# A change to a kernel

A Trainium2 kernel in Tile. Each change is traced through the code before it is run; then its result is given, and at the end why.

## The reference

~~~python
import math
import jax, jax.numpy as jnp
from jax import lax
import numpy as np
D_MODEL = 1024
BATCH = 1
SEQ = 2048
DEPTH = 1
GLA_HEADS = 4
GLA_DK = 64
GLA_DV = 128
GLA_QK_WIDTH = GLA_HEADS * GLA_DK
GLA_WIDTH = GLA_HEADS * GLA_DV
GATE_RANK = 16
GATE_NORMALIZER = 16.0
CHUNK = 64
CONV_WIDTH = D_MODEL // 2
CONV_GROUPS = 8
CONV_K = 3
MIX_WIDTH = GLA_WIDTH + CONV_WIDTH
D_FF = int(math.ceil(8 * D_MODEL / 3 / 256) * 256)
NORM_EPS = 1e-6
COL_Q = GLA_QK_WIDTH
COL_K = GLA_QK_WIDTH
COL_V = GLA_WIDTH
COL_G = GLA_WIDTH
COL_A = GATE_RANK
COL_CB = CONV_WIDTH
COL_CC = CONV_WIDTH
COL_CH = CONV_WIDTH
IN_COLS = COL_Q + COL_K + COL_V + COL_G + COL_A + COL_CB + COL_CC + COL_CH
kernel_name = "hymba_gla_shortconv_block"
def rmsnorm(x, g):
    xf = x.astype(jnp.float32)
    y = xf * lax.rsqrt(jnp.mean(xf * xf, axis=-1, keepdims=True) + NORM_EPS)
    return (y * g.astype(jnp.float32)).astype(x.dtype)
def gla_chunked(q, k, v, log_a):
    bsz, seq, heads, dk = q.shape
    dv = v.shape[-1]
    n_chunks = seq // CHUNK
    def to_chunks(t):
        return t.astype(jnp.float32).reshape(bsz, n_chunks, CHUNK, heads, t.shape[-1]).transpose(1, 0, 3, 2, 4)
    q, k, v, log_a = to_chunks(q), to_chunks(k), to_chunks(v), to_chunks(log_a)
    b = jnp.cumsum(log_a, axis=-2)
    b_last = b[..., -1:, :]
    q_i = q * jnp.exp(b)
    k_i = k * jnp.exp(-b)
    k_s = k * jnp.exp(b_last - b)
    causal = jnp.tril(jnp.ones((CHUNK, CHUNK), dtype=bool))
    scores = jnp.einsum('nbhck,nbhsk->nbhcs', q_i, k_i)
    scores = jnp.where(causal, scores, 0.0)
    o_intra = jnp.einsum('nbhcs,nbhsv->nbhcv', scores, v)
    chunk_kv = jnp.einsum('nbhsk,nbhsv->nbhkv', k_s, v)
    chunk_decay = jnp.exp(b_last[..., 0, :])
    def step(state, inp):
        dec, kv_c = inp
        return dec[..., None] * state + kv_c, state
    state0 = jnp.zeros((bsz, heads, dk, dv), jnp.float32)
    _, state_prev = lax.scan(step, state0, (chunk_decay, chunk_kv))
    o_inter = jnp.einsum('nbhck,nbhkv->nbhcv', q_i, state_prev)
    o = o_intra + o_inter
    return o.transpose(1, 0, 3, 2, 4).reshape(bsz, seq, heads, dv)
def causal_depthwise_conv(u, w):
    seq = u.shape[1]
    u_pad = jnp.pad(u, ((0, 0), (CONV_K - 1, 0), (0, 0)))
    y = w[0] * u_pad[:, 0:seq]
    for j in range(1, CONV_K):
        y = y + w[j] * u_pad[:, j:j + seq]
    return y
def setup_inputs(seed: int = 0) -> dict:
    key = jax.random.key(seed)
    ks = jax.random.split(key, 16)
    f32 = jnp.float32
    n = lambda k, shape, scale: (jax.random.normal(k, shape, f32) * scale)
    return {
        "x": n(ks[0], (BATCH, SEQ, D_MODEL), 1.0),
        "norm1_g": 1.0 + n(ks[1], (DEPTH, D_MODEL), 0.02),
        "w_in": n(ks[2], (DEPTH, D_MODEL, IN_COLS), D_MODEL ** -0.5),
        "w_gate_up": n(ks[3], (DEPTH, GATE_RANK, GLA_QK_WIDTH), GATE_RANK ** -0.5),
        "b_gate": n(ks[4], (DEPTH, GLA_QK_WIDTH), 0.01),
        "gla_norm_g": 1.0 + n(ks[5], (DEPTH, GLA_DV), 0.02),
        "conv_w": n(ks[6], (DEPTH, CONV_K, CONV_WIDTH), CONV_K ** -0.5),
        "w_out": n(ks[7], (DEPTH, MIX_WIDTH, D_MODEL), MIX_WIDTH ** -0.5),
        "norm2_g": 1.0 + n(ks[8], (DEPTH, D_MODEL), 0.02),
        "w_ffn_gate": n(ks[9], (DEPTH, D_MODEL, D_FF), D_MODEL ** -0.5),
        "w_ffn_up": n(ks[10], (DEPTH, D_MODEL, D_FF), D_MODEL ** -0.5),
        "w_ffn_down": n(ks[11], (DEPTH, D_FF, D_MODEL), D_FF ** -0.5),
        "norm_f_g": 1.0 + n(ks[12], (D_MODEL,), 0.02),
    }
def reference(x, norm1_g, w_in, w_gate_up, b_gate, gla_norm_g, conv_w, w_out,
              norm2_g, w_ffn_gate, w_ffn_up, w_ffn_down, norm_f_g):
    bsz, seq, _ = x.shape
    splits = np.cumsum([COL_Q, COL_K, COL_V, COL_G, COL_A, COL_CB, COL_CC])
    for l in range(DEPTH):
        h = rmsnorm(x, norm1_g[l])
        proj = h @ w_in[l]
        p_q, p_k, p_v, p_g, p_a, c_b, c_c, c_h = jnp.split(proj, splits, axis=-1)
        q = p_q.reshape(bsz, seq, GLA_HEADS, GLA_DK) * (GLA_DK ** -0.5)
        k = p_k.reshape(bsz, seq, GLA_HEADS, GLA_DK)
        v = p_v.reshape(bsz, seq, GLA_HEADS, GLA_DV)
        gate_logits = (p_a @ w_gate_up[l] + b_gate[l]).astype(jnp.float32)
        log_a = (jax.nn.log_sigmoid(gate_logits) / GATE_NORMALIZER).reshape(bsz, seq, GLA_HEADS, GLA_DK)
        o = gla_chunked(q, k, v, log_a)
        o = rmsnorm(o, gla_norm_g[l]).astype(x.dtype)
        o = o * jax.nn.silu(p_g.reshape(bsz, seq, GLA_HEADS, GLA_DV))
        o_gla = o.reshape(bsz, seq, GLA_WIDTH)
        u = c_c * c_h
        o_conv = c_b * causal_depthwise_conv(u, conv_w[l])
        mixed = jnp.concatenate([o_gla, o_conv], axis=-1) @ w_out[l]
        x = x + mixed
        h2 = rmsnorm(x, norm2_g[l])
        ffn = (jax.nn.silu(h2 @ w_ffn_gate[l]) * (h2 @ w_ffn_up[l])) @ w_ffn_down[l]
        x = x + ffn
    return rmsnorm(x, norm_f_g)
_drawn_inputs = setup_inputs
def setup_inputs(seed=0):
    import zlib
    import numpy as np
    out = dict(_drawn_inputs(seed))
    spreads = {}
    factors = {'b_gate': 8.0, 'gla_norm_g': 6.834, 'norm2_g': 4.98, 'norm_f_g': 2.887}
    for name, (base, spread) in spreads.items():
        noise = np.random.default_rng([zlib.crc32(name.encode()), seed]).standard_normal(out[name].shape)
        drawn = base * np.exp(spread * noise) if base else spread * noise
        out[name] = __import__('jax').numpy.asarray(drawn.astype(out[name].dtype))
    for name, factor in factors.items():
        out[name] = (out[name] * factor).astype(out[name].dtype)
    return out
~~~

## The kernel

This version passes the check below. Parts that the changes do not touch are left out, as marked.

~~~python
from contextlib import ExitStack, contextmanager
from collections import deque
from functools import partial
from itertools import chain
import concourse.bass as bass
import concourse.tile as tile
from concourse import mybir
from concourse._compat import with_exitstack
from concourse.masks import make_identity
F32 = mybir.dt.float32
F32R = mybir.dt.float32r
U32 = mybir.dt.uint32
# ... lines 13 to 16 left out
DRAM = bass.MemoryType.DRAM
P = 128
D = 1024
SEQ = 2048
PB = 512
NB = SEQ // PB
KD = D // P
PT = PB // P
HEADS = 4
# ... lines 26 to 32 left out
PRODUCTS = [
    ("A11", "B11"), ("S1", "T1"), ("S2", "T2"), ("A12", "B21"),
    ("S3", "T3"), ("S4", "B22"), ("A22", "T4"),
]
LATER = ("B21", "T3", "B22", "T4")
WHOLE = ("T3", "B22", "T4")
# ... lines 39 to 41 left out
def tile_hymba_block(ctx, tc, x, xt, win, wa, wgu, wout, wffn, wdown, wdown_first, small, out):
    nc = tc.nc
    act, dve, pool, pe = nc.scalar, nc.vector, nc.gpsimd, nc.tensor
    def pool_of(name, bufs, **kw):
        return ctx.enter_context(tc.tile_pool(name=name, bufs=bufs, **kw))
# ... lines 47 to 50 left out
    tp = pool_of("tp", 9)
    tiny = pool_of("tiny", 2)
    ps = pool_of("ps", 8, space=PSUM)
    dram = pool_of("dram", 1, space=DRAM)
    mixing = ExitStack()
    mixer = mixing.enter_context(tc.tile_pool(name="mixer", bufs=1))
    mtiny = mixing.enter_context(tc.tile_pool(name="mtiny", bufs=2))
    bx = [mixing.enter_context(tc.tile_pool(name="bx", bufs=11)), None]
# ... lines 59 to 78 left out
    scores = mixer.tile([P, HEADS, P], F32, name="scores")
# ... lines 80 to 84 left out
    def scratch(name, n):
        return [
            [dram.tile([P, PB], F32, name=f"{name}{b}_{i}") for i in range(n)] for b in range(NB)
        ]
    def made_ahead(name, n):
        return dram.tile([P, PB] if n in WHOLE else [P, 2, PB], F32, name=name)
    s_kq, s_d, s_v, s_g = scratch("sk", 4), scratch("sd", 2), scratch("sv", 4), scratch("sg", 4)
    s_x1 = scratch("sx", KD)
    parts = [[], [], [2], [2]]
    s_mix = scratch("sm", 4)
    s_pair = {
# ... lines 96 to 101 stand in the diff
            for k in range(4)
        ]
        for n in ("T1", "T2", "T3", "T4")
    }
    s_act = [
        [
            {
                n: made_ahead(f"sa{half}_{m}_{n}", n)
                for n in ("B11", "B12", "B21", "B22", "T1", "T2", "T3", "T4")
            }
            for m in range(NF // 2)
        ]
        for half in range(2)
    ]
    s_h2 = {n: [dram.tile([P, PB], F32, name=f"sf{n}_{k}") for k in range(4)] for n in LATER}
# ... lines 117 to 126 left out
    def tt(name):
        return tp.tile([P, PB], F32, name=name, tag="t")
    def bt(name, shape=(P, PB)):
        return bx[0].tile(list(shape), F32, name=name, tag="b")
    def load(dst, src):
        return nc.sync.dma_start(dst, src)
    def store(dst, src):
        return nc.sync.dma_start(dst, src)
    last_hi, last_lo, raw_loads, last_exp = [], [], [], []
    last_out = []
    unit_splits, unsplit, held, last_plus, with_marks = [], [], [], [], []
    all_plus = []
    @contextmanager
    def behind(marks):
        with ExitStack() as stack:
            for m in marks:
                stack.enter_context(tc.issue_after(m.ins))
            yield
    tails, late, ordered = {}, [], []
    def queued(eng, issue):
        with behind([tails[eng]] if eng in tails else []):
            tails[eng] = issue()
        return tails[eng]
    def catch_up():
        while late:
            last_lo[:] = [queued(dve, late.pop(0))]
    def split_in_order(src, hi, lo, gain=None):
        scale = 1.0 if gain is None else gain
        last_hi[:] = [queued(act, lambda: act.activation(hi, src, AF.Copy, scale=scale))]
        catch_up()
        top = hi.bitcast(F32)
        if gain is None:
            late.append(lambda: dve.tensor_tensor(lo, src, top, ALU.subtract))
        else:
            late.append(
                lambda: dve.scalar_tensor_tensor(lo, src, gain, top, ALU.mult, ALU.subtract)
            )
    def split(src, hi, lo):
        if ordered:
            return split_in_order(src, hi, lo)
        last_hi[:] = [act.activation(hi, src, AF.Copy)]
        last_lo[:] = [dve.tensor_tensor(lo, src, hi.bitcast(F32), ALU.subtract)]
        return last_lo[0]
# ... lines 170 to 174 left out
    def newton(y, v, l, y0):
        dve.tensor_tensor(l, y0, y0, ALU.mult)
        dve.scalar_tensor_tensor(l, l, -0.5, v, ALU.mult, ALU.mult)
        dve.scalar_tensor_tensor(y, l, 1.5, y0, ALU.add, ALU.mult)
    def column_rstd(ssq, n, rb=None):
        rb = ssq if rb is None else rb
        tot = bank("tot")
        pe.matmul(tot[:], ones[:], ssq[:], start=True, stop=True)
        finish_rstd(rb, tot, n)
        return rb
    def position_rstd(n, rbs, *sums):
        s, rb = bank("rs"), bank("rb_ps")
        tot, v, l = [s[:, i * PT : (i + 1) * PT] for i in range(3)]
        y = tiny.tile([P, PT], F32, name="py", tag="py")[:]
        for t in range(PT):
            for i, ssq in enumerate(sums):
# ... lines 191 to 194 left out
        dve.tensor_scalar(v, tot, 1.0 / n, EPS, ALU.mult, ALU.add)
        rsqrt_by_exponent(v, l, y)
        rep = bt("rep", (P, PT, P))
        last_rep[:] = [
            dve.tensor_copy(rep[:], y.rearrange("p (t c) -> p t c", c=1).to_broadcast([P, PT, P]))
        ]
        yield
        for t in range(PT):
            pe.transpose(rb[:, t * P : (t + 1) * P], rep[:, t, :], ident[:])
        rbs.append(rb)
    def rsqrt_by_exponent(v, l, y):
        li = l.bitcast(I32)
        dve.tensor_scalar(li, v.bitcast(I32), 1, None, ALU.arith_shift_right)
        dve.tensor_scalar(y.bitcast(I32), li, -1, 0x5F3759DF, ALU.mult, ALU.add)
        for _ in range(3):
            dve.tensor_tensor(l, v, y, ALU.mult)
            dve.scalar_tensor_tensor(l, l, -0.5, y, ALU.mult, ALU.mult)
            dve.scalar_tensor_tensor(y, l, 1.5, y, ALU.add, ALU.mult)
    last_rep = []
    def finish_rstd(v, tot, n, rb=None):
        l, y0 = bt("l"), bt("y0")
        act.activation(l[:], tot[:], AF.Ln, bias=eps[:], scale=1.0 / n)
        last_exp[:] = [act.activation(y0[:], l[:], AF.Exp, scale=-0.5)]
# ... lines 218 to 224 stand in the diff
                next(background[0])
                return
            except StopIteration:
                background.pop(0)
    def tick():
        pace[0] += 1
        if ordered:
            return
        if pace[0] % 2 == 0 or hurry:
            step()
            if steady and pace[0] % 4 == 0:
# ... lines 236 to 243 stand in the diff
        for other in others:
            for _ in other:
                yield
                if next(one, True) is None:
                    yield
        yield from one
    def unhurried():
        hurry.clear()
        steady.append(True)
        yield
    def pause(n):
        for _ in range(n):
            yield
    def hastened(steps, n):
        hasty.append(True)
        for i, _ in enumerate(steps):
# ... lines 260 to 265 stand in the diff
        with_marks.clear()
        steady.clear()
    def drain_background(until=lambda: False):
        while background and not until():
            step()
    def split_op(src):
        o = opp.tile([P, 2, PB], F32R, name="op", tag="op")
        split(src, o[:, 0, :], o[:, 1, :])
        return o
    def no_operands():
        return {b: [] for _, b in PRODUCTS}
    def combine(src, g, rb, put):
        order = [kj for k in range(4) for kj in ((k, 0), (k, 1), (k + 4, 1), (k + 4, 0))]
        ahead, made = deque(), deque()
        def fetch():
            if order:
                k, j = order.pop(0)
                h = bt("h")
                load(h[:], src(k, j))
                ahead.append((k, j, h))
        def quad():
            k, j, h = ahead.popleft()
            fetch()
            with behind(last_plus if with_marks else []):
                return scaled(col(g + k), rb[j], h)
        def keep(*args):
            made.append(args)
            if not with_marks:
                put(*made.popleft())
        def kept():
            while made:
                with behind(last_out + last_plus):
                    put(*made.popleft())
        def subtract(y, a, b):
            with behind(last_plus if with_marks else []):
                dve.tensor_tensor(y, a, b, ALU.subtract)
        fetch()
        fetch()
        for k in range(4):
            kept()
            b11 = quad()
            keep("B11", k, b11)
            yield
            kept()
            b12, t1 = quad(), bt("t1")
            subtract(t1[:], b12[:], b11[:])
            keep("T1", k, t1)
            yield
            kept()
            b22 = quad()
            subtract(t1[:], b22[:], t1[:])
            keep("T2", k, t1)
            yield
            kept()
            subtract(b12[:], b22[:], b12[:])
            keep("T3", k, b12)
            yield
            kept()
            b21 = quad()
            keep("B21", k, b21)
            yield
            kept()
            subtract(t1[:], b21[:], t1[:])
            keep("T4", k, t1)
            yield
            kept()
            keep("B22", k, b22)
# ... lines 333 to 335 left out
    def weight_quarter(src):
        n = src.shape[-1] if len(src.shape) == 2 else PB
        if halves:
            h = halves.pop()
        else:
            h = wqp.tile([P, 2, PB], F32R, name="wq", tag="wq")
            if n == PB // 2:
                halves.append(h[:, :, n:])
            h = h[:, :, 0:n]
        hi, lo = h[:, 0, :], h[:, 1, :]
        if len(src.shape) == 3:
            hi, lo = [y.rearrange("p (k c) -> p k c", c=P) for y in (hi, lo)]
        split(src, hi, lo)
        catch_up()
        return h
    def raw_weights(src):
# ... lines 352 to 354 left out
        raw_loads.append(load(raw, src))
        return raw
    def unit_weights(src, raw=None, between=()):
        between = iter(between)
        def others():
            for job in next(between, ()):
                job()
        s1 = rawp.tile([P, PB], F32, name="s1", tag="s1", bufs=1)
        if src is None:
            a11, a12, a22, a21 = raw
            s1 = s1.rearrange("p (k c) -> p k c", c=P)
        else:
            raw = raw_weights(src) if raw is None else raw
# ... lines 368 to 375 left out
        mix(s1, a21, a22, ALU.add)
        mix(a21, a11, a21, ALU.subtract)
        mix(a11, s1, a11, ALU.subtract)
# ... lines 379 to 386 left out
        mix(a12, a12, a11, ALU.subtract)
# ... lines 388 to 390 left out
        halves.clear()
        return w
    def weights_in_step(src, w, after):
        raw = raw_weights(src)
        a11, a12, a22, a21 = [raw[:, i, :] for i in range(4)]
        s1 = rawp.tile([P, PB], F32, name="s1", tag="s1", bufs=1)[:]
        w["A11"] = weight_quarter(a11)
        with behind([all_plus[-after]]):
            dve.tensor_tensor(s1, a21, a22, ALU.add)
            dve.tensor_tensor(a21, a11, a21, ALU.subtract)
            dve.tensor_tensor(a11, s1, a11, ALU.subtract)
# ... lines 402 to 404 left out
        with behind(last_out + last_plus):
            w["S3"] = weight_quarter(a21)
            dve.tensor_tensor(a12, a12, a11, ALU.subtract)
        yield
        with behind(last_out + last_plus):
            w["S4"] = weight_quarter(a12)
        yield
        with behind(last_out + last_plus):
# ... lines 413 to 422 left out
    def unit(src, ops, into=None, onto=None, raw=None, between=(), rest=None, after=None, midway=None):
# ... lines 424 to 434 left out
        def mul(i, o=None):
            first = o is None
# ... lines 437 to 509 left out
    def row_stats(b):
        ssq = mtiny.tile([P, PT, 2], F32, name="ssq", tag="ssq")
        def fetch(t):
            xs = [bt("xn") for _ in range(2)]
            for e, xn in enumerate(xs):
                r0 = b * PB + t * P
                load(xn[:], x[r0 : r0 + P, e * PB : (e + 1) * PB])
            return xs
# ... lines 518 to 542 left out
    def opening():
# ... lines 544 to 551 left out
            squares[b] = mtiny.tile([P, PT, 2], F32, name="ssq", tag="ssq")
# ... lines 553 to 648 left out
        def turn(rep, mark):
            rb = bank("rb_ps")
            with behind([mark]):
                for t in range(PT):
                    done = pe.transpose(rb[:, t * P : (t + 1) * P], rep[:, t, :], ident[:])
# ... lines 654 to 663 left out
        ops = no_operands()
# ... lines 665 to 675 left out
        def made(n):
# ... lines 677 to 698 left out
        for _ in range(12):
            pe.matmul(warm[:, 0:P], ones[:], ones[:], start=True, stop=True)
        turned(0)
        for _ in range(9):
# ... lines 703 to 732 left out
        rb_ps, done = turn(rep, mark)
# ... lines 734 to 762 left out
        rb1, done = turn(rep, mark)
# ... lines 764 to 791 left out
        for _ in gates:
            pass
        catch_up()
        steps = gate(0, ops, mark)
# ... lines 796 to 809 left out
    def scaled(g, rb, h, into=None):
        y = h if into is None else into
        dve.scalar_tensor_tensor(y[:], h[:], g, rb[:], ALU.mult, ALU.mult)
        return y
    def gate_weights():
        raw = bt("wa", (P, KD, 32))
        load(raw[:], wa)
# ... lines 817 to 819 left out
        with behind(unit_splits):
            split(r0, top[:, :, 2, :], top[:, :, 3, :])
            split(r0, top[:, :, 4, :], top[:, :, 5, :])
            split(r1, low[:, :, 2, :], low[:, :, 3, :])
        yield
    def h1_ahead():
        def put(n, k, h):
            if n in WHOLE:
                store(s_h1[n][k][:], h[:])
                return
            hi, lo = [bx[0].tile([P, PB], F32R, name=e, tag="b") for e in ("hi", "lo")]
            split(h[:], hi[:], lo[:])
            for e, y in enumerate((hi, lo)):
                store(s_h1[n][k][:, e, :], y[:].bitcast(F32))
        for b in (2, 3):
            rb = []
            yield from rows_rstd(squares[b][:, :, 0], rb)
            rbs[b] = rb[0]
        yield from combine(lambda k, j: xt[2 + j, :, k, :], C_G1, (rbs[2], rbs[3]), put)
    def load_pairs(src):
        ops = no_operands()
        for _, n in PRODUCTS:
# ... lines 842 to 845 left out
    def load_undivided(src):
        o = opp.tile([P, 2, PB], F32R, name="op", tag="op")
        load(o[:, 1, :].bitcast(F32), src[:])
        return o
    def load_whole(src):
        o = load_undivided(src)
        split(o[:, 1, :].bitcast(F32), o[:, 0, :], o[:, 1, :])
        return o
    def load_pair(src):
        o = opp.tile([P, 2, PB], F32R, name="op", tag="op")
        load(o[:].bitcast(F32), src[:])
        return o
    def second_factor():
# ... lines 859 to 862 left out
        dve.tensor_tensor(
            wgu_sb[low, :], factor[low, 0:256], wgu_sb[low, :].bitcast(F32), ALU.subtract
        )
    def gate(half, ops, mark=None):
        a = bank("a_ps")
        names = "B11", "T1", "B21", "B22"
        with behind([mark] if mark else []):
            for n in names:
                for k in range(4):
                    q = {"B11": 3 * k + 1, "T1": 3 * k, "B21": 2 * k + 13, "B22": 2 * k + 12}[n]
                    w = wa_sb[:, 32 * q : 32 * q + P]
                    for e in range(2):
                        pe.matmul(
                            a[:], w, ops[n][k][:, e, :],
                            start=(n, k, e) == ("B11", 0, 0),
                            stop=n == "B22" and k == 3 and e == 1, skip_group_check=True,
                        )
        if mark:
            yield
        stacks = []
        if half == 0:
            second_factor()
        for j in range(2):
            stack = bx[0].tile([96, PB], F32R, name="a_sb", tag="b")
            r, low = [slice(32 * n, 32 * n + 32) for n in (j, 1 - j)]
            with behind(held):
                act.activation(stack[r, :], a[r, :], AF.Copy)
                act.activation(stack[64:96, :], a[r, :], AF.Copy)
                dve.tensor_tensor(stack[low, :], a[r, :], stack[r, :].bitcast(F32), ALU.subtract)
            stacks.append(stack)
        yield
        for j in range(2):
            small = decays[2 * half + j] = [
                mtiny.tile([P, 2, PT], F32, name=n, tag=n, bufs=4) for n in ("em", "dn", "el")
            ]
            for i in range(2):
                z = bank("z")
                pe.matmul(
                    z[:], wgu_sb[:, i * P : (i + 1) * P], stacks[j][:], start=True, stop=True
                )
                forget_gate(2 * half + j, i, z, *small)
                yield
    def forget_gate(b, i, z, em, dn, el):
        bg = col(C_BG + i)
        t1, t2 = bt("g1"), bt("g2")
        act.activation(t1[:], z[:], AF.Abs, bias=bg)
        act.activation(t2[:], z[:], AF.Relu, bias=minus_bg[:, i : i + 1], scale=-1.0)
        act.activation(t1[:], t1[:], AF.Exp, scale=-1.0)
        act.activation(t1[:], t1[:], AF.Ln, bias=one_t)
        dve.scalar_tensor_tensor(t2[:], t2[:], -1.0, t1[:], ALU.mult, ALU.subtract)
        for t in range(PT):
            s = slice(t * P, (t + 1) * P)
            dve.tensor_tensor_scan(t1[:, s], ones[:], t2[:, s], 0.0, ALU.mult, ALU.add)
        bs = t1.rearrange("p (a b) -> p a b", b=P)
        dd = t2.rearrange("p (a b) -> p a b", b=P)
        act.activation(em[:, i, :], bs[:, :, 63], AF.Exp, scale=1.0 / 16.0)
        dve.tensor_tensor(dd, bs, bs[:, :, 63:64].to_broadcast([P, PT, P]), ALU.subtract)
        act.activation(el[:, i, :], dd[:, :, P - 1], AF.Exp, scale=1.0 / 16.0)
        dve.tensor_tensor(dn[:, i, :], em[:, i, :], el[:, i, :], ALU.mult)
        store(s_d[b][i][:], t2[:])
    def in_proj(half, ops, raw=None, between=(), rest=None):
# ... lines 924 to 929 left out
        for dst, i0 in ((s_kq, 0), (s_kq, 2), (s_v, 0), (s_v, 2)):
            if half == 0 and dst is s_kq:
                continue
            for r, j, c, p in next(units):
                store(dst[2 * half + j][i0 + r][:], settled(c, p)[:])
        for i0 in (0, 2):
            for r, j, c, p in next(units):
                store(s_g[2 * half + j][i0 + r][:], silu(c, p)[:])
        if half:
            background.append(hastened(gla_half(half), 12))
        for i0 in (0, 2):
            cc = {(r, j): settled(c, p) for r, j, c, p in next(units)}
            ch = {(r, j): c for r, j, c, _ in next(units)}
            for r in range(2):
                i = i0 + r
                left = halo[:, i, :]
                for j in range(2):
                    s = tp.tile([P, PB + 2], F32, name="u", tag="t")
                    dve.tensor_tensor(s[:, 2:], ch[r, j][:], cc[r, j][:], ALU.mult)
                    act.activation(s[:, 0:2], left, AF.Copy)
                    left = s[:, PB : PB + 2]
                    y = cc[r, j]
                    act.activation(y[:], s[:, 0:PB], AF.Copy, scale=col(C_CW + i))
                    for n in (1, 2):
                        dve.scalar_tensor_tensor(
                            y[:], s[:, n : n + PB], col(C_CW + 4 * n + i), y[:], ALU.mult, ALU.add
                        )
                if half == 0:
                    act.activation(halo[:, i, :], left, AF.Copy)
            made = {}
# ... lines 960 to 970 stand in the diff
            tables = act.preload_act_table_set("natural_log_exp_and_others")
        fetched = gla_fetch(*chunks[0])
        yield
        if half:
            yield
        with tc.issue_after(tables.ins):
            cur = gla_scaled(*fetched)
        yield
        o = None
        for n, (b, t) in enumerate(chunks):
            s = gla_scores(b, t, *cur)
            yield
            if n + 1 < len(chunks):
# ... lines 984 to 989 stand in the diff
            yield
        yield from gla_finish(b, t, *o)
        done.add((b, t))
        yield
    decays = {}
    done = set()
    def gla_fetch(b, t):
        s = slice(t * P, (t + 1) * P)
        kq, e, vt, g = [bt(n, (P, 4, P)) for n in ("kq", "ee", "vt", "gt")]
        for dst, src in ((kq, s_kq[b]), (e[:, 2:4, :], s_d[b]), (vt, s_v[b]), (g, s_g[b])):
            for i, r in enumerate(src):
                load(dst[:, i, :], r[:, s])
# ... lines 1002 to 1010 left out
    def gla_scores(b, t, kq, kt, v, g):
# ... lines 1012 to 1022 left out
        v_ps = ps.tile([P, HEADS, P], F32, name="v_ps", tag="mm")
        for h in range(HEADS):
# ... lines 1025 to 1032 left out
    def gla_outputs(b, t, kq, kt, v, g):
        first = b == 0 and t == 0
        _, dn, el = decays[b]
        o = [ps.tile([P, 2, P], F32, name="o_ps", tag="mm") for _ in range(2)]
        for i in range(2):
            for e in range(2):
                h = 2 * i + e
                pe.matmul(
                    o[e][:, i, :], scores[:, h, :], v[:, h, :], start=i == 0, stop=first,
                    skip_group_check=True,
                )
        for i in range(0 if first else 2):
# ... lines 1045 to 1050 left out
        if b < NB - 1 or t < PT - 1:
# ... lines 1052 to 1058 left out
            for i in range(2):
                last = el[:, i, t : t + 1]
                if first:
                    dve.tensor_scalar(state[i][:], kv[:, i, :], last, None, ALU.mult)
                else:
                    kvs = mtiny.tile([P, P], F32, name="kvs", tag="kvs", bufs=1)
                    dve.tensor_scalar(kvs[:], kv[:, i, :], last, None, ALU.mult)
                    dve.scalar_tensor_tensor(
                        state[i][:], state[i][:], dn[:, i, t : t + 1], kvs[:], ALU.mult, ALU.add
                    )
        ssq, l, y0 = [mtiny.tile([P, HEADS], F32, name=n, tag=n) for n in ("hsq", "hl", "hy")]
        sq = mtiny.tile([P, P], F32, name="sq", tag="rep")
        for h in range(HEADS):
# ... lines 1072 to 1074 left out
        dve.tensor_scalar(ssq[:], ssq[:], 1.0 / P, EPS, ALU.mult, ALU.add)
        rsqrt(ssq[:], ssq[:], l[:], y0[:])
        osb = bt("osb", (P, HEADS, P))
# ... lines 1078 to 1084 left out
    def gla_finish(b, t, osb, g):
        ot = ps.tile([P, HEADS, P], F32, name="ot", tag="mm")
        for h in range(HEADS):
# ... lines 1088 to 1090 left out
        if b < 2:
            store(s_gla[b][:, :, t * P : (t + 1) * P], osb[:])
            return
        with behind(last_out + last_plus):
            split(osb[:], g[:].bitcast(F32R), osb[:].bitcast(F32R))
        for e, y in enumerate((g, osb)):
            store(s_gla[b][:, :, e, t * P : (t + 1) * P], y[:])
    def plain_weights(src, n):
        raw = rawp.tile([P, 4, PB], F32, name="raw", tag="raw")
        load(raw[:, 0:n, :], src)
        for i in (n // 2 + i if i < n // 2 else i - n // 2 for i in range(n)):
            h = weight_quarter(raw[:, i, :])
            for k in range(4):
                yield h[:, 0, k * P : (k + 1) * P], h[:, 1, k * P : (k + 1) * P]
    def sum_squares(ssq, y, first):
        if first:
            act.activation(ssq[:], y, AF.Square)
        else:
# ... lines 1109 to 1166 stand in the diff
            ops[n] = [(load_pair if paired else load_undivided)(p) for p in src[n]]
            if not paired:
                undivided[n] = ops[n]
        return ops
    def residual(d0):
        y = {}
        for i, (r, j) in enumerate(((0, 0), (1, 1), (0, 1), (1, 0))):
            if d0 or i > 1:
# ... lines 1175 to 1181 stand in the diff
        def fetch(d0):
            onto[d0] = residual(d0)
        ssq = [
            tiny.tile([P, PB], F32, name=f"ssx{j}", tag=f"ssx{j}", bufs=1) for j in range(2)
        ]
        for d0 in range(0, KD, 2):
            raw = raw_weights(wout[d0 // 2]).rearrange("p a (b e c) -> p (a b) e c", e=2, c=P)
            quads = [raw[:, 4 * h : 4 * h + 4, e, :] for e, h in ((0, 1), (0, 0), (1, 0), (1, 1))]
            more = partial(fetch, d0 + 2) if d0 + 2 < KD else None
# ... lines 1191 to 1204 stand in the diff
        ssq, half = [], 1
        ws = chain.from_iterable(plain_weights(wout[u], 4) for u in range(4))
        for d0 in range(0, KD, 2):
            o = {(e, j): bank() for e in range(2) for j in range(2)}
            for n, k in enumerate(LATE_HEADS):
                for e in range(2):
                    wh, wl = next(ws)
                    for j in range(2):
                        m = ops[k][j]
                        pe.matmul(o[e, j][:], wh, m[:, 0, :], start=n == 0, stop=False)
                        pe.matmul(o[e, j][:], wh, m[:, 1, :], start=False, stop=False)
# ... lines 1216 to 1219 left out
                if n == 3:
                    ys = {}
                    for e in range(2):
                        for j in range(2):
                            ys[e, j] = tt("y")
                            load(ys[e, j][:], xt[2 * half + j, :, d0 + e, :])
                for _ in range(1 if d0 == KD - 2 else 2):
                    next(rest if d0 == KD - 2 else ahead, None)
                tick()
            if d0 == 0:
                ssq += [
                    tiny.tile([P, PB], F32, name=f"ssx{j}", tag=f"ssx{j}", bufs=1)
                    for j in range(2)
                ]
            for e in range(2):
                for j in range(2):
                    b, dt = 2 * half + j, d0 + e
                    y = ys[e, j]
                    dve.tensor_tensor(y[:], y[:], o[e, j][:], ALU.add)
                    store(s_x1[b][dt][:], y[:])
                    sum_squares(ssq[j], y[:], dt == 0)
        return ssq
    def h2_first(ssq, ops):
        for _ in range(6):
            yield
        rb = []
        for j in range(2):
            rb.append(tiny.tile([P, PB], F32, name="rb2", tag="rb"))
            column_rstd(ssq[j], D, rb[j])
# ... lines 1249 to 1251 left out
        def put(n, k, h):
            if n in LATER:
                store(s_h2[n][k][:], h[:])
            else:
                ops[n].append(split_op(h[:]))
        yield from combine(lambda k, j: s_x1[j][k][:], C_G2, rb, put)
    def h2_rest(ops):
        hs = deque()
        order = [(n, k) for n in LATER[:-1] for k in range(4)]
        def fetch():
            if order:
                n, k = order.pop(0)
                h = bt("h")
                load(h[:], s_h2[n][k][:])
                hs.append((n, h))
        for _ in range(4):
            fetch()
        while hs:
            for _ in range(2):
                n, h = hs.popleft()
                ops[n].append(split_op(h[:]))
                fetch()
            yield
        for k in range(4):
            o = opp.tile([P, 2, PB], F32R, name="op", tag="op")
            whole = o[:, 1, :].bitcast(F32)
            load(whole, s_h2[LATER[-1]][k][:])
            ops[LATER[-1]].append(o)
            unsplit.append((whole, o))
    def h2_ahead(ssq):
        rb = []
        for j in range(2):
            yield
            yield from position_rstd(D, rb, ssq[j])
            yield
        def put(n, k, h):
            if n in WHOLE:
                store(s_h2p[n][k][:], h[:])
            else:
                store_split(s_h2p[n][k], h)
        yield from combine(lambda k, j: s_x1[2 + j][k][:], C_G2, rb, put)
    def load_h2():
        ops, loads = no_operands(), raw_loads[-2]
        for _, n in PRODUCTS:
            for k in range(4):
                with tc.issue_after(loads.ins):
                    o = (load_whole if n in WHOLE else load_pair)(s_h2p[n][k])
                ops[n].append(o)
        return ops
    def ffn_up(half, ops):
        for m in range(NF // 2):
            first = half == 1 and m == 0
            us = unit(wffn[2 * m], ops, after=3 if first else None)
            sg = {(r, j): silu(c, p) for r, j, c, p in us}
            for r, j, c, _ in unit(wffn[2 * m + 1], ops, after=2 if first else None):
                s = sg[r, j]
                dve.tensor_tensor(s[:], c[:], s[:], ALU.mult)
            b11, b12, b21, b22 = [sg[r, j] for r in range(2) for j in range(2)]
            t1, t2, t3, t4 = [bt(n) for n in ("t1", "t2", "t3", "t4")]
            for y, p, q in ((t1, b12, b11), (t2, b22, t1), (t3, b22, b12), (t4, b21, t2)):
                dve.tensor_tensor(y[:], p[:], q[:], ALU.subtract)
            values = [("B11", b11), ("B21", b21), ("B22", b22)]
            if half == 1 and m >= LAST_GROUP:
                values.append(("B12", b12))
            values += [("T1", t1), ("T2", t2), ("T3", t3), ("T4", t4)]
            background.insert(0, split_later(s_act[half][m], values))
    def split_later(dst, values):
        for n, y in values:
            if n in WHOLE:
                store(dst[n][:], y[:])
        for n, y in values:
            if n not in WHOLE:
                store_split(dst[n], y)
                yield
    def store_split(dst, y):
        o = bx[1].tile([P, 2, PB], F32R, name="so", tag="so")
        split(y[:], o[:, 0, :], o[:, 1, :])
        store(dst[:], o[:].bitcast(F32))
    def act_op(half, m, n):
        return (load_whole if n in WHOLE else load_pair)(s_act[half][m][n])
    def ffn_down(half):
        y, early = {}, {}
        def group_op(m, n):
            return early.pop((m, n)) if (m, n) in early else act_op(half, m, n)
        for u, m0 in enumerate(GROUPS):
# ... lines 1337 to 1347 left out
            if last and half:
                begun = set()
                ssq = [
                    tiny.tile([P, PB], F32, name=f"ssx{j}", tag=f"ssx{j}", bufs=1) for j in range(2)
                ]
            for d0 in range(0, KD, 2):
# ... lines 1354 to 1387 left out
    def finish_later(half):
        for j in range(2):
            ssq = tiny.tile([P, PB], F32, name="ssx0", tag="ssx0", bufs=1)
# ... lines 1391 to 1396 left out
            rb = []
# ... lines 1398 to 1404 left out
    def last_unit(src, ops, b12, y, ssq):
# ... lines 1406 to 1421 left out
        def add_up(part, q, first=True, last=True):
            _, c0, n = parts[part]
            if first:
                totals[part] = bank("rs")
            tot = totals[part]
            with behind([order[pe]]):
                for t in range(n // P):
                    c = c0 + t * P
                    order[pe] = pe.matmul(
                        tot[:, t : t + 1], q[:, c : c + P], one_t,
                        start=first and t == 0, stop=last, skip_group_check=True,
                    )
        def factors(part, *between):
            n = parts[part][2] // P
            tot = totals[part]
            v, y0 = [tiny.tile([P, PT], F32, name="py", tag="py")[:, 0:n] for _ in range(2)]
            l = tot[:, PT : PT + n]
            between = iter(between)
            then(dve, lambda: dve.tensor_scalar(v, tot[:, 0:n], 1.0 / D, EPS, ALU.mult, ALU.add))
# ... lines 1441 to 1446 left out
            then(dve, lambda: dve.scalar_tensor_tensor(v, l, 1.5, y0, ALU.add, ALU.mult))
            rep = reps[part] = bt("rep", (P, PT, P))
# ... lines 1449 to 1453 left out
        def spread(part, copied=True):
            rb = rbs[part] = bank("rb_ps")
            j, _, n = parts[part]
            with behind([order[pe]]):
                for t in range(n // P):
                    order[pe] = pe.transpose(
                        rb[:, t * P : (t + 1) * P], reps[part][:, t, :], ident[:]
# ... lines 1461 to 1467 left out
        def scale(part, d, eng, queue):
            j, _, n = parts[part]
            by = rbs[part][:, 0:n] if eng is dve else copies[part]
            yy = y[d, j][:, sl(part)]
            then(eng, lambda: eng.tensor_tensor(yy, yy, by, ALU.mult))
            with behind([order[act]] if queue is nc.scalar else []):
                queue.dma_start(out[2 + j, :, d, sl(part)], yy)
        def columns_of(part, r, mid=None):
            j, _, n = parts[part]
            o = bank()
            for i in range(2):
                p = columns[j][i]
                if i and mid is not None:
                    mid()
                with behind([order[pe]] if pe in order else []):
                    for k in range(len(b12)):
                        cs = slice(k * P, (k + 1) * P)
                        wq = w[2 * r + i]
                        for wi, xi in ((0, 0), (0, 1), (1, 0)):
                            order[pe] = pe.matmul(
                                o[:, 0:n], wq[:, wi, cs], p[k][:, xi, sl(part)],
                                start=i == 0 and k == 0 and wi + xi == 0,
                                stop=i == 1 and k == len(b12) - 1 and wi == 1,
# ... lines 1491 to 1493 left out
        def taken(part, r, o):
# ... lines 1495 to 1498 left out
            then(dve, lambda: dve.tensor_tensor(yy, o[:, 0:n], yy, ALU.add))
# ... lines 1500 to 1502 left out
        def summed(part, r, eng):
            j, _, n = parts[part]
            s = sl(part)
            then(
                eng,
                lambda: eng.tensor_tensor(ssq[j][:, s], ssq[j][:, s], q[j, r][:, s], ALU.add),
# ... lines 1509 to 1514 left out
        q = {(j, r): tt("q") for j in range(2) for r in range(2)}
# ... lines 1516 to 1542 left out
        add_up("p1", q[1, 0], first=False, last=False)
# ... lines 1544 to 1548 left out
        add_up("p1", q[1, 1], first=False)
# ... lines 1550 to 1555 left out
            scale("p1", d, pool, ac)
        for d in range(5):
            scale("p1", d, dve, ac if d % 2 else sp)
    act.preload_act_table_set("natural_log_exp_and_others")
    ops, raw, between, steps, rest = opening()
    hurry.append(True)
    background.extend(
        [
            in_turn(steps, row_stats(2), row_stats(3)), unhurried(), h1_paced(),
        ]
    )
# ... lines 1567 to 1575 stand in the diff
    ssq = out_proj_in_sevens(residual(0), mix_operands())
    drain_background(lambda: (3, PT - 1) in done)
    h2 = no_operands()
    ssq = out_proj(build_mix(), h2_first(ssq, h2), h2_rest(h2))
    ahead.append(h2_ahead(ssq))
    mixing.close()
    bx[:] = [
        ctx.enter_context(tc.tile_pool(name=n, bufs=bufs, reuse_waits="tile"))
        for n, bufs in (("fx", 11), ("fo", 3))
    ]
    for half in range(2):
# ... lines 1587 to 1589 left out
    for _ in ahead[0]:
        pass
_INS = ["x", "xt", "win", "wa", "wgu", "wout", "wffn", "wdown", "wdown_first", "small"]
_OUTS = [((NB, P, KD, PB), "float32")]
def _layout(i):
# ... lines 1595 to 1600 left out
    def tiles(m, c0):
        return m[:, c0 : c0 + P].reshape(-1, P, P)
    def unit(m, c0, c1):
        t0, t1 = tiles(m, c0), tiles(m, c1)
        quads = [t0[:4], t0[4:], t1[4:], t1[:4]]
        return np.stack(quads).transpose(2, 0, 1, 3).reshape(P, 4, PB)
    win = [unit(w, s, s + P) for s in (k, q, v, v + 256, g, g + 256)]
    for i0 in (0, 256):
        win += [unit(w, s + i0, s + i0 + P) for s in (cc, ch, cb)]
# ... lines 1610 to 1617 left out
    def stream(m, n, group):
        t = np.stack([tiles(m, d * P) for d in range(KD)])
# ... lines 1620 to 1622 left out
    def down(m0, n):
        us = []
        for d0 in range(0, KD, 2):
            t0, t1 = [tiles(wd, (d0 + e) * P)[2 * m0 : 2 * (m0 + n)] for e in range(2)]
            us.append(np.stack([t0[0::2], t0[1::2], t1[1::2], t1[0::2]]))
# ... lines 1628 to 1638 left out
    return {
        "x": c(x),
        "xt": c(x.reshape(NB, PB, KD, P).transpose(0, 3, 2, 1)),
# ... lines 1642 to 1650 left out
def kernel(**inputs):
# ... lines 1652 to 1654 left out
    from concourse import mybir as _mybir
    from concourse.bass_utils import run_bass_kernel_spmd as _run
# ... lines 1657 to 1659 left out
    for name in _INS:
        a = given[name]
        arrays[f"in_{name}_dram"] = a
        args.append(
            nc.dram_tensor(
# ... lines 1665 to 1667 left out
    for i, (shape, dtype) in enumerate(_OUTS):
        dt = _mybir.dt.from_np(_np.dtype(dtype))
        args.append(nc.dram_tensor(f"out_{i}_dram", shape, dt, kind="ExternalOutput").ap())
# ... lines 1671 to 1675 left out
~~~

## The check

Each version is built for the chip and then run in the instruction-level simulator with its race detector on. The run must end, and the outputs must be finite and agree with the reference within bounds. A version can fail by a data race, a semaphore race, a deadlock, NaN or inf, wrong values, a read of memory that it has not written, or a refusal by the build. The simulator fills memory that was never written with NaN and refuses most reads of bytes that still belong to an earlier tile. Tile gives a tile its slot at its first write; tiles of one tag take their slots in the order in which the code first writes them, while other ready work may be reordered; a deadlock over slots is found when the kernel is built. The race detector takes semaphore waits and drains, with what follows from them, as order. Queue order serves between TensorE's matmuls and transposes, except in the row-tile case below; on another engine it does not order a compute instruction's write after an earlier compute instruction's read, whatever the distance. It also counts as data races, when nothing orders them, two engines on one PSUM bank and 32-partition quadrant, reads included; two matmuls from different row tiles of one tiling mode into one bank and quadrant; and two Pool instructions in which different Q7 cores both read or both write the same 16 partitions, the cores being counted from each operand's start partition. A wait on an engine's compute instruction covers its earlier compute instructions. Most reads of SBUF or PSUM bytes last written under another tensor's name are refused, padding included.

## Change 1, to the kernel above

~~~diff
--- before.py
+++ after.py
@@ -96,6 +96,7 @@
         n: [dram.tile([P, 2, PB], F32, name=f"sp{n}_{k}") for k in range(4)] for n in ("B11", "T1")
     }
     s_gla = [dram.tile([P, HEADS] + parts[b] + [PB], F32, name=f"sgla{b}") for b in range(NB)]
+    s_whole = [dram.tile([P, PB], F32, name=f"sw{k}") for k in range(4)]
     s_diff = {
         n: [
             dram.tile([P, 2, PB] if n == "T2" else [P, PB], F32, name=f"sd{n}_{k}")
@@ -218,7 +219,7 @@
         dve.tensor_scalar(v[:], tot[:], 1.0 / n, EPS, ALU.mult, ALU.add)
         newton((v if rb is None else rb)[:], v[:], l[:], y0[:])
     background = []
-    pace, ahead, hurry, steady, hasty, pairs = [0], [], [], [], [], []
+    pace, ahead, hurry, steady, hasty = [0], [], [], [], []
     def step():
         while background:
             try:
@@ -236,8 +237,6 @@
                 step()
         elif hasty and pace[0] % 4 == 3:
             step()
-        elif pairs and pace[0] % 4 == 1:
-            next(pairs[0], None)
         elif ahead and pace[0] % 4 == 1:
             next(ahead[0], None)
     def in_turn(one, *others):
@@ -260,6 +259,7 @@
             if i == n:
                 hasty.clear()
             yield
+        hasty.clear()
     def h1_paced():
         with_marks.append(True)
         yield from h1_ahead()
@@ -960,11 +960,19 @@
             for r, j, c, _ in next(units):
                 y = made[r, j] = cc[r, j]
                 dve.tensor_tensor(y[:], c[:], y[:], ALU.mult)
-                store(s_mix[2 * half + j][i0 + r][:], y[:])
                 if half == 0 and (r, 1 - j) in made:
                     t1 = tt("t1")
-                    dve.tensor_tensor(t1[:], made[r, 1][:], made[r, 0][:], ALU.subtract)
+                    dve.tensor_tensor(t1[:], made[r, 0][:], made[r, 1][:], ALU.subtract)
                     store(s_diff["T1"][i0 + r][:], t1[:])
+                    store_pair(s_pair["T1"][i0 + r], t1)
+                    store_pair(s_pair["B11"][i0 + r], made[r, 1])
+                if half or j == 0:
+                    store(s_mix[2 * half + j][i0 + r][:], y[:])
+    def store_pair(dst, y):
+        hi = tp.tile([P, PB], F32R, name="hi", tag="t")
+        split(y[:], hi[:], y[:].bitcast(F32R))
+        for e, p in enumerate((hi[:].bitcast(F32), y[:])):
+            store(dst[:, e, :], p)
     def gla_half(half):
         chunks = [(b, t) for b in (2 * half, 2 * half + 1) for t in range(PT)]
         with tc.issue_after(last_silu[0].ins):
@@ -984,6 +992,7 @@
                 fetched = gla_fetch(*chunks[n + 1])
             if o is not None:
                 yield from gla_finish(*chunks[n - 1], *o)
+                done.add(chunks[n - 1])
             o = gla_outputs(b, t, *s)
             if n + 1 < len(chunks):
                 cur = gla_scaled(*fetched)
@@ -1109,58 +1118,53 @@
             q = tt("q")
             act.activation(q[:], y, AF.Square)
             dve.tensor_tensor(ssq[:], ssq[:], q[:], ALU.add)
-    def mix_differences():
-        hurry.append(True)
-        def fetch(k):
-            tiles = []
-            for src in (s_mix[1][k][:], s_gla[1][:, k], s_diff["T1"][k][:], s_gla[0][:, k]):
-                tiles.append(bt("h"))
-                load(tiles[-1][:], src)
-            return tiles
-        def subtract(y, a, b):
-            with behind(last_plus):
-                dve.tensor_tensor(y[:], a[:], b[:], ALU.subtract)
-        tiles = fetch(0)
-        yield
+    def mixes_within(attention):
+        made = mixes_early()
+        for _ in attention:
+            yield
+            if (0, PT - 1) in done and next(made, True) is None:
+                yield
+        yield from made
+        yield from mixes_late()
+        done.add("mixes")
+    def mixed_tile(name, i):
+        tag = ("ssx0", "ssx1", "rb", "rb")[i]
+        return tiny.tile([P, PB], F32, name=name, tag=tag, bufs=1 if i < 2 else 2)
+    def mix_tiles(srcs, first=0):
+        tiles = [mixed_tile("mx", first + i) for i in range(len(srcs))]
+        for y, src in zip(tiles, srcs):
+            load(y[:], src)
+        return tiles
+    def subtract(y, a, b):
+        with behind(last_plus):
+            dve.tensor_tensor(y[:], a[:], b[:], ALU.subtract)
+    def mixes_early():
         for k in range(4):
-            b12, b22, t1, b21 = tiles
+            t1, b22, b12 = mix_tiles((s_diff["T1"][k][:], s_gla[0][:, k], s_mix[0][k][:]))
+            yield
             subtract(b12, b22, b12)
             store(s_diff["T3"][k][:], b12[:])
             subtract(b22, b22, t1)
-            if k < 3:
-                tiles = fetch(k + 1)
-            yield
-            subtract(b21, b21, b22)
-            store(s_diff["T4"][k][:], b21[:])
-            hi = bx[0].tile([P, PB], F32R, name="hi", tag="b")
+            store(s_whole[k][:], b22[:])
+            hi, lo = mixed_tile("hi", 3), t1
             with behind(last_out + last_plus):
-                split(b22[:], hi[:], b22[:].bitcast(F32R))
-            for e, p in enumerate((hi, b22)):
-                store(s_diff["T2"][k][:, e, :], p[:].bitcast(F32))
-            yield
-        hurry.clear()
-        done.add("mixes")
-    def hurried(steps):
-        hurry.append(True)
-        yield from steps
-        hurry.clear()
-    def early_pairs():
-        for n, sources in (("B11", s_mix[0]), ("T1", s_diff["T1"])):
-            for k in range(4):
-                h = tt("h")
-                load(h[:], sources[k][:])
-                yield
-                hi = tp.tile([P, PB], F32R, name="hi", tag="t")
-                with behind(last_out + last_plus):
-                    split(h[:], hi[:], h[:].bitcast(F32R))
-                for e, p in enumerate((hi, h)):
-                    store(s_pair[n][k][:, e, :], p[:].bitcast(F32))
-                yield
+                split(b22[:], hi[:].bitcast(F32R), lo[:].bitcast(F32R))
+            for e, y in enumerate((hi, lo)):
+                store(s_diff["T2"][k][:, e, :], y[:])
+            yield
+    def mixes_late():
+        for k in (0, 2):
+            pairs = [
+                mix_tiles((s_whole[k + i][:], s_gla[1][:, k + i]), 2 * i) for i in range(2)
+            ]
+            yield
+            for i, (t2, b21) in enumerate(pairs):
+                subtract(t2, t2, b21)
+                store(s_diff["T4"][k + i][:], t2[:])
+            yield
     def mix_operands():
-        for _ in pairs.pop():
-            pass
-        src = {"B21": [s_gla[0][:, k] for k in range(4)]}
-        src.update({"B22": [s_gla[1][:, k] for k in range(4)], **s_diff, **s_pair})
+        src = {"B21": [s_gla[1][:, k] for k in range(4)]}
+        src.update({"B22": [s_gla[0][:, k] for k in range(4)], **s_diff, **s_pair})
         ops = no_operands()
         for _, n in PRODUCTS:
             paired = n in ("B11", "T1", "T2")
@@ -1175,7 +1179,7 @@
                 y[r, j] = tt("y")
             else:
                 y[r, j] = tiny.tile([P, PB], F32, name="y", tag="rb")
-            load(y[r, j][:], xt[j, :, d0 + r, :])
+            load(y[r, j][:], xt[1 - j, :, d0 + r, :])
         return y
     def out_proj_in_sevens(first, ops):
         onto = {0: first}
@@ -1191,14 +1195,14 @@
             unit(None, ops, onto=onto[d0], raw=quads, midway=more)
             for r, j in ((0, 0), (1, 1), (0, 1), (1, 0)):
                 y = onto[d0][r, j]
-                store(s_x1[j][d0 + r][:], y[:])
-                sum_squares(ssq[j], y[:], d0 == 0 and r == j)
+                store(s_x1[1 - j][d0 + r][:], y[:])
+                sum_squares(ssq[1 - j], y[:], d0 == 0 and r == j)
         return ssq
     def build_mix():
         def pair(b, k):
             if k < HEADS:
                 return load_pair(s_gla[b][:, k])
-            with behind([all_plus[-4]]):
+            with behind([all_plus[-4]] if k < HEADS + 2 else last_out + last_plus):
                 return load_whole(s_mix[b][k - HEADS])
         return {k: [pair(2 + j, k) for j in range(2)] for k in LATE_HEADS}
     def out_proj(ops, ahead, rest):
@@ -1567,9 +1571,8 @@
     in_proj(0, ops, raw, between, rest)
     drain_background()
     ops = load_pairs(s_h1)
-    pairs.append(early_pairs())
     background.extend(
-        [pause(3), hurried(gate(1, ops)), hastened(gla_half(0), 20), mix_differences()]
+        [pause(3), hastened(chain(gate(1, ops), mixes_within(gla_half(0))), 70)]
     )
     in_proj(1, ops)
     drain_background(lambda: "mixes" in done)
~~~

### Trace

1. The hunks in the diff's order.
- `s_whole`: four new DRAM tiles [128, 512] F32.
- `pairs` and its `elif` in `tick` go. While `hurry` is empty, the slots `pace % 4 == 1` now go to `ahead` only.
- `hastened` gets a closing `hasty.clear()`.
- The conv tail of `in_proj`: the T1 operands are swapped, `store_pair` fills `s_pair["T1"]` and `s_pair["B11"]`, and `s_mix[1]` is no longer stored.
- `gla_half`: `done.add(chunks[n - 1])` per chunk.
- `mix_differences`, `hurried` and `early_pairs` give way to `mixes_within`, `mixes_early` and `mixes_late`, on tiny tags ssx0, ssx1 and rb.
- `mix_operands`, `residual` and the sevens: blocks 0 and 1 trade places.
- `build_mix`: different order edges for the later conv tiles.
- The main body queues a single hastened chain.

2. Roles of the factors. Before: B11 = `s_mix[0]`, B12 = `s_mix[1]`, B21 = `s_gla[0]`, B22 = `s_gla[1]`. After: B11 is `made[r, 1]`, B12 is `s_mix[0]`, B21 is `s_gla[1]`, B22 is `s_gla[0]`. Column 1 of the product is now block 1 and column 2 is block 0. `residual` loads `xt[1 - j]`, and the output goes to `s_x1[1 - j]` and `ssq[1 - j]`, so the swap is followed through. First contributions: (r, j) = (0, 0) starts `ssq[1]` and (1, 1) starts `ssq[0]`. Each sum starts once and before its other terms: order (0,0), (1,1), (0,1), (1,0).

3. Are the conv pairs written before they are read? For half 0, once both j exist, `t1 = made[r, 0] - made[r, 1]` is stored to `s_diff["T1"][i0 + r]`, with i0 in {0, 2} and r in {0, 1}, so k = 0..3 are all covered. `store_pair` then writes both planes of `s_pair`. The split overwrites `t1` and `made[r, 1]` in place after the subtraction and the T1 store were traced, so Tile orders those as WAR. `s_mix[0]` is stored under `j == 0` from `made[r, 0]`, which `store_pair` never alters. If `ordered` were non-empty, the low part would be deferred past its store; where it is cleared is left out. `h1_ahead.put` uses the same split-then-store in background steps, which `tick` withholds while `ordered` is set, and the conv units come at the end of `in_proj(0)`. No fault is shown here.

4. Sources of `mixes_early`. Its guard is `(0, PT - 1) in done`. In `gla_half(0)` at n = 4 the finish of chunk (0, 3) is exhausted and then added to `done`, so all four column slices of `s_gla[0]` are traced as written. `s_mix[0]` and T1 come from `in_proj(0)`. `mixes_late` runs after the attention generator ends, when `s_gla[1]` is complete, and `s_whole[k]` was stored in `mixes_early`. The reads follow writes under the same names.

5. Slots. Each early trip takes ssx0 (t1), ssx1 (b22), rb (b12), rb (hi). With rb at two buffers, the next trip's b12 waits on the previous b12's store, which needs nothing later. `lo` is t1, whose last other use is `subtract(b22, b22, t1)`. A late trip uses ssx0, ssx1, rb, rb: four tiles in four slots. Can the out-projection's ssx and rb tiles collide? They are created after `drain_background(lambda: "mixes" in done)`, and `residual(0)` takes two rb tiles once the mix tiles are dead. No cycle appears in the printed lines.

6. Engine legality. The subtracts take two SBUF tensors, both starting at partition 0, on the Vector engine. The Trainium skill's warning about inputs in different quadrants is not met. `hi` and `lo` are F32 tiles written through F32R bitcasts, and the plain DMAs read them as F32 without a cast. No PSUM bank is newly touched.

7. Formulas, checked against the convention of `unit`, which the diff leaves alone. `combine` gives T1 = B12 - B11, T2 = B22 - T1, T3 = B22 - B12, and T4 from `subtract(t1[:], b21[:], t1[:])`, where t1 holds T2: T4 = B21 - T2. `ffn_up` agrees: `(t4, b21, t2)` with p - q. The removed code agrees too: `subtract(b21, b21, b22)` with b22 holding T2.

8. The new lines, for k = 0. T1 = mix0 - mix1 = B12 - B11, which matches. `subtract(b12, b22, b12)` gives gla0 - mix0 = B22 - B12 = T3, which matches. `subtract(b22, b22, t1)` gives T2, which matches and goes to `s_whole[0]`. In `mixes_late`, `(t2, b21)` are `s_whole[0]` and `s_gla[1][:, 0]`, and `subtract(t2, t2, b21)` gives T2 - B21. That is the negative of the convention, for k = 1, 2 and 3 as well.

9. Could a sign elsewhere offset this? `mix_operands` passes `s_diff["T4"]` straight on through `**s_diff`. The quads order from `wout` is unchanged and `unit(None, ops, ...)` gets no sign argument. Swapping the blocks as columns of B permutes columns only; with B11..B22 redefined consistently, T4 must still be B21 - T2. Nothing printed compensates.

10. Size of the error. The product A22·T4 enters its output quadrant with the wrong sign, so that quadrant is off by 2·A22·(B21 - T2). T4 = B21 - B22 + B12 - B11 is a combination of full-sized mixer activations, not a small residue. The error flows into x1 for the affected rows, then through norm2 and the FFN to the output. It is finite and far above rounding.

11. Remaining places. `build_mix` only alters order edges to already issued instructions. `hastened` clears its flag, and `drain_background` finishes whatever is left, with "mixes" added at the end of `mixes_within`. The gla pacing changes when things are issued, not what they read.

12. Forecast: ordering, slots and written-before-read close on the printed lines. The reversed T4 subtraction is certain on every schedule, so the run should end with finite but wrong outputs.

Verdict before the run: it gives wrong values (chance of passing: 4 in 100).

### Result

The version gave wrong values.

~~~text
output 0 (1, 2048, 1024): relative error 6.944e-01 (under 2e-2 is asked for); farthest at (0, 600, 343): 7.431593418121338 for -11.055004119873047
~~~

## Trying a fix

Step 8 names the fault: `subtract(t2, t2, b21)` stores T2 - B21 as T4. Position 600 of the message lies in block 1, positions 512 to 1023, which is now column 1; step 10's wrongly signed A22·T4 quadrant fits 6.944e-01 against 2e-2.

~~~diff
--- before.py
+++ after.py
@@ -1160,5 +1160,5 @@
             yield
             for i, (t2, b21) in enumerate(pairs):
-                subtract(t2, t2, b21)
+                subtract(t2, b21, t2)
                 store(s_diff["T4"][k + i][:], t2[:])
             yield
~~~

The stored T4 becomes B21 - T2, as in `combine` and `ffn_up`, for all four k. T1, T2 and T3 already match the exchanged columns. Only the operand order changes: the output still overwrites `t2`, and tiles, slots, engines and dependencies stay the same. The failing run ended with finite values, so a race or deadlock is unlikely; the remaining risk is a second wrong value hidden behind this one. Chance of passing: 95 in 100.

The patched version passed the check.

The pass confirms that reversing the operands of this one subtraction is enough: no second wrong value beyond the check's bounds lay behind it. The patch cures the fault, adds no order and gives up no part of the change. The printed lines show no other T4 with that sign. The exchanged blocks, new tiles and single hastened chain were checked only together, and the patched version was not run on a chip.

## Why change 1 failed

The rule comes from the kernel's own code: each derived factor has one formula, sign included, wherever the seven products are used, because `mix_operands` hands the stored value on and `unit` is given no sign. Before the change the line `subtract(b21, b21, b22)`, with `b22` holding T2, kept that formula. A chip would compute the same wrong sign, since this is plain arithmetic and not a matter of order.

The trace in hindsight. Steps 7 and 8 decided it, by setting down the convention and carrying the factors through the new lines; steps 9 and 10 then followed the sign to the output. Step 3 rested on left-out lines for where `ordered` is cleared, step 5 on left-out lines that may take tiles of the same tags, and step 9 on the body of `unit`, of which little is printed. The patched version passing settles those doubts as far as the check reaches: the exchanged blocks, the slots and the store order all stand unchanged in it.

To carry over. When a change renames or swaps the factors of a seven-product scheme, work out every derived factor with its sign, including the last one made in a separate generator, and compare it with the same factor elsewhere in the kernel.
